# A change to a kernel

A Trainium2 kernel in raw Bass. Each change is traced through the code before it is run; then its result is given, and at the end why.

## The inputs

From the reference program:

~~~python
D_MODEL = 1024
BATCH = 1
SEQ = 256
DEPTH = 1
DEC_BATCH = 8
DEC_SEQ = 8
PAST_LEN = 2048
PAGE_SIZE = 128
HEAD_DIM = 64
MIX_WIDTH = D_MODEL
CONV_CH = MIX_WIDTH // 4
CONV_K = 31
NSA_HEADS = MIX_WIDTH // 2 // HEAD_DIM
NSA_KV_HEADS = max(1, NSA_HEADS // 4)
GQA_GROUP = NSA_HEADS // NSA_KV_HEADS
CMP_BLOCK = 64
SEL_BLOCK = 64
N_SEL = 16
WINDOW = 512
Q_BLOCK = 64
FORCE_SCORE = 1e4
RET_HEADS = MIX_WIDTH // 4 // HEAD_DIM
RET_CHUNK = 128
N_EXPERTS = 32
TOP_K = 4
D_FF = D_MODEL
SWIGLU_LIMIT = 7.0
SWIGLU_ALPHA = 1.702
MOE_BLOCK = 128
PLE_DIM = 256
DEEPNORM_ALPHA = (2 * DEPTH) ** 0.25
DEEPNORM_BETA = (8 * DEPTH) ** -0.25
LN_EPS = 1e-5
NEG_INF = -1e30
TINY = 1e-30
COL_CONV = 2 * CONV_CH
COL_Q = NSA_HEADS * HEAD_DIM
COL_KV = 6 * NSA_KV_HEADS * HEAD_DIM
COL_GATE = 3 * NSA_HEADS
COL_RET = 4 * RET_HEADS * HEAD_DIM
IN_COLS = COL_CONV + COL_Q + COL_KV + COL_GATE + COL_RET
kernel_name = 'hybrid_conv_nsa_retention_moe_decoder_step'
~~~

The reference program's inputs, by name, type and shape:

~~~text
x_prompt: float32 [1, 256, 1024]
x_sample: float32 [8, 8, 1024]
p_prompt: float32 [1, 1, 256, 256]
p_sample: float32 [1, 8, 8, 256]
cache_nsa_kv: float32 [1, 160, 128, 4, 2, 64]
cache_win_kv: float32 [1, 8, 512, 2, 2, 64]
state_ret: float32 [1, 8, 4, 64, 64]
state_conv: float32 [1, 8, 30, 256]
page_table: int32 [8, 16]
w_in: float32 [1, 1024, 2840]
w_out: float32 [1, 1024, 1024]
conv_w: float32 [1, 31, 256]
conv_b: float32 [1, 256]
conv_ln_g: float32 [1, 256]
conv_ln_b: float32 [1, 256]
ret_norm_g: float32 [1, 256]
ln1_g: float32 [1, 1024]
ln1_b: float32 [1, 1024]
w_router: float32 [1, 1024, 32]
b_router: float32 [1, 32]
w_up: float32 [1, 32, 1024, 2048]
b_up: float32 [1, 32, 2048]
w_down: float32 [1, 32, 1024, 1024]
b_down: float32 [1, 32, 1024]
w_ple: float32 [1, 256, 1024]
w_plg: float32 [1, 1024, 1024]
ln2_g: float32 [1, 1024]
ln2_b: float32 [1, 1024]
~~~

## The kernel

This version passes the check below. Parts that the changes do not touch are left out, as marked.

~~~python
import math
F = 4
D, NPR, NB, TS = 1024, 256, 8, 8
NSM = NB * TS
NT = NPR + NSM
KT = D // 128
HD, HEADS, KV, GQ = 64, 8, 2, 4
PAST, PAGE = 2048, 128
NPG = PAST // PAGE
WIN = 512
RH, CC, CK = 4, 256, 31
NE, TOPK, FF, PLE = 32, 4, 1024, 256
CAP = 128
ROUNDS = -(-NT // CAP)
ALPHA = 2 ** 0.25
EPS, TINY, NEG = 1e-5, 1e-30, -1e30
LIMIT, SALPHA = 7.0, 1.702
MT = [128, 128, 64]
TQ, TCK, TSK, TWK, TRQ, TRK, TA, TG, TCV, TSV, TWV, TGATE, TRV, TRG = 0, 4, 5, 6, 7, 9, 11, 13, 15, 16, 17, 18, 19, 21
NTILE = 23
def const_layout():
    sizes = dict(ident=128, lower=128, ones=128, headsum=128, iota=128, kdec=RH, kdec_s=RH,
# ... lines 23 to 27 left out
        at = 0
# ... lines 29 to 33 left out
def constants():
# ... lines 35 to 37 left out
    def put(name, a):
        a = np.asarray(a, np.float64).reshape(a.shape[0], -1)
        o, w = lay[name]
        c = retention if name in late else early
        assert a.shape[1] == w, (name, a.shape, w)
        c[:a.shape[0], o:o + w] = a.astype(np.float32)
# ... lines 44 to 50 left out
    put("iota", np.tile(np.arange(128.0), (128, 1)))
# ... lines 52 to 55 left out
    ds = q[None, :] - q[:, None]
# ... lines 57 to 74 left out
    for k in range(4):
        ok = (q[None, :] // 8 == (2 * k + b2)[:, None]) & ((q % 8)[None, :] <= t[:, None])
        new.append(np.tile(np.where(ok, -slope[:, None] * (t[:, None] - (q % 8)[None, :]), NEG), (1, 2)))
# ... lines 78 to 122 left out
def build(nc, A, O):
# ... lines 124 to 127 left out
    ALU, ACT, AX = mybir.AluOpType, mybir.ActivationFunctionType, mybir.AxisListType.X
    MUL, ADD, SUB, MAXOP = ALU.mult, ALU.add, ALU.subtract, ALU.max
    JOB = jobs()
    LAY, NCONST, NLATE, LATE = const_layout()
    TE, VE, SE, GE = nc.tensor, nc.vector, nc.scalar, nc.gpsimd
    ctx = ExitStack()
    with ctx:
        def sem(name):
            return ctx.enter_context(nc.semaphore(name))
        def many(name, n):
            return [sem(f"{name}{k}") for k in range(n)]
        SLOT = 2048
        YCOLS = 2 * D + 3 * 128
        SIZE = 52960 - 8 * SLOT - YCOLS
        with nc.sbuf_tensor("early", [128, 8 * SLOT], f32) as early_part, nc.sbuf_tensor("early_rows", [128, YCOLS], f32) as early_rows:
            pass
        w_hi = ctx.enter_context(nc.sbuf_tensor("w_hi", [128, 3, SLOT], f32r))
        w_lo = ctx.enter_context(nc.sbuf_tensor("w_lo", [128, 3, SLOT], f32r))
        x_split = ctx.enter_context(nc.sbuf_tensor("x_split", [128, 4, 8 * CAP], f32r))
        y_split = ctx.enter_context(nc.sbuf_tensor("y_split", [128, YCOLS], f32r))
        arena = ctx.enter_context(nc.sbuf_tensor("arena", [128, SIZE], f32))
        page_ids = ctx.enter_context(nc.sbuf_tensor("page_ids", [1, NB * NPG], i32))
        items_i = ctx.enter_context(nc.sbuf_tensor("items_i", [1, 1], i32))
        top_i = ctx.enter_context(nc.sbuf_tensor("top_i", [128, 3, 8], u32))
        conv_w = ctx.enter_context(nc.sbuf_tensor("conv_w", [128, 2, CK + 1], f32))
        psum = ctx.enter_context(nc.psum_tensor("psum", [128, 8, 512], f32))
        def split(a, dims):
            if len(dims) == 1:
                return a
            names = "abcd"[:len(dims)]
            return a.rearrange(f"p ({' '.join(names)}) -> p {' '.join(names)}",
                               **{x: d for x, d in zip(names, dims)})
        class Cut:
            def __init__(self, at, end, of=None):
                self.at, self.end, self.of = at, end, arena if of is None else of
            def take(self, *dims):
                a = self.of[:, self.at:self.at + math.prod(dims)]
                self.at += math.prod(dims)
                assert self.at <= self.end, (dims, self.at, self.end)
                return split(a, dims)
# ... lines 168 to 174 left out
        sel_slot = [slots01[:, 0], slots01[:, 1], slots23[:, 0], slots23[:, 1]]
# ... lines 176 to 185 left out
        def const(name, *dims):
            o, n = LAY[name]
            return split((late_sb if name in LATE else early_sb)[:, o:o + n], dims or (n,))
# ... lines 189 to 198 left out
        win = xc.take(4, 2, 512)
        PT = xc.take(22, 128)
        assert xc.at <= X0 + 3072 + 4096
        xc.at = X0 + 3072 + 4096
# ... lines 203 to 226 left out
        conv_t = Cut(C0 - NPR, C0).take(NPR)
# ... lines 228 to 234 left out
        NI = ROUNDS * NE
# ... lines 236 to 238 left out
        r1 = ec.take(8)
        stats2, mv2, rstd2 = ec.take(2, 6), ec.take(2), ec.take(1)
        slot_no, slot_fold, turner, turn_fold, few = ec.take(CAP), ec.take(CAP), ec.take(128), ec.take(128), ec.take(NI + 8)
        P, PG, PGT = ec.take(3, CAP), ec.take(3, CAP), ec.take(384)
# ... lines 243 to 245 left out
        act_sb = Cut(U0 + 6 * D, C0).take(8, CAP)
        chunk_in = [arena[:, k * SLOT:(k + 1) * SLOT] for k in range(4)] + [arena[:, R0:R0 + SLOT], arena[:, M0:M0 + SLOT]]
        assert SLOT <= KT * NT and SLOT == 2 * D
        many_i = page_ids
        bdn = hu[:, 0:D]
        sg = hu[:, D:2 * D]
        GTs = PGT[:, 0:NT]
        assert ec.at <= SIZE
        y_hi, y_lo = y_split[:, 0:D], y_split[:, D:2 * D]
        PT01 = y_split[:, 2 * D:].rearrange("p (m n) -> p m n", m=3)
        x_hi, x_lo, act_hi, act_lo = (x_split[:, k].rearrange("p (k n) -> p k n", k=8) for k in range(4))
        bank_full, bank_free = many("bank_full", 8), many("bank_free", 8)
        const_in, late_in, x_in, ids_in = sem("const_in"), sem("late_in"), sem("x_in"), sem("ids_in")
        w_in_here, cmp_here, sel_here = many("w_in_here", 4), many("cmp_here", 2), many("sel_here", 4)
        batch_means = sem("batch_means")
        conv_in, vec_in, wout_in, plg_in, ple_in = sem("conv_in"), sem("vec_in"), sem("wout_in"), sem("plg_in"), sem("ple_in")
        sin_in, xrow_in, ln1_in, ln2_in, moe_in = sem("sin_in"), sem("xrow_in"), sem("ln1_in"), sem("ln2_in"), sem("moe_in")
# ... lines 263 to 275 left out
        w_here, hi_ready, lo_ready, lo_ready2, chunk_used = many("w_here", 6), sem("hi_ready"), sem("lo_ready"), sem("lo_ready2"), sem("chunk_used")
# ... lines 277 to 283 left out
        rows_out, states_out, wincopy_out, conv_out = sem("rows_out"), sem("states_out"), sem("wincopy_out"), sem("conv_out")
        dve_step, act_step, pool_step, dve_loop, dve_tail = sem("dve_step"), sem("act_step"), sem("pool_step"), sem("dve_loop"), sem("dve_tail")
        def bank(job):
            return JOB[job] % 8
        def ps(job):
            return psum[:, bank(job), :]
        def full(eng, job):
            eng.wait_ge(bank_full[bank(job)], JOB[job] // 8 + 1)
        def freed(eng, job):
            eng.wait_ge(bank_free[bank(job)], JOB[job] // 8 + 1)
        def open_bank(pe, job):
            if JOB[job] >= 8:
                pe.wait_ge(bank_free[bank(job)], JOB[job] // 8)
        def steps(eng, s, start=0):
            n = [0]
            def seen(ins):
                n[0] += 1
                ins.then_inc(s, 1)
                eng.wait_ge(s, start + n[0])
            seen.count = n
            return seen
        DVE_COLS = 5 * SLOT // 8
        CONV_STEPS = 2 * 2 * (1 + 2 * (CK - 1))
        NSLOPE = [-(2.0 ** -(hh + 1)) for hh in range(HEADS)]
        block = ctx.enter_context(nc.Block())
        @block.sync
        def _(sp):
            sp.dma_start(page_ids[:, :], A["page_table"]).then_inc(ids_in, 16)
            page_regs = [sp.alloc_register(f"page{n}") for n in range(4)]
            def page_value(reg):
                return sp.snap(reg, min_val=0, max_val=A["pages"].shape[0] - 1)
            def page_loads(b, dst, part, here):
                with sp.Fori(0, NPG // 4) as k:
                    sp.load(page_regs, page_ids[0:1, bass.ds(k * 4 + b * NPG, 4)])
                    pages = [page_value(reg) for reg in page_regs]
                    for n, page in enumerate(pages):
                        sp.dma_start(dst[:, bass.ds(k * 1024 + n * 256, 256)],
                                     A["pages"][bass.ds(page, 1), :, part * 256:part * 256 + 256].rearrange("a p n -> (a p) n")).then_inc(here, 16)
            def cmp_load(b):
                if b >= 2:
                    sp.wait_ge(batch_means, b - 1)
                page_loads(b, cmp_slot[:, b % 2].rearrange("p a b c -> p (a b c)"), 0, cmp_here[b % 2])
            def sel_load(b):
                if b >= 4:
                    full(sp, ("o", (b - 4) // 2))
                elif b == 3:
                    full(sp, ("proj", NTILE - 1))
                page_loads(b, sel_slot[b % 4].rearrange("p a b c -> p (a b c)"), 1, sel_here[b % 4])
                sp.dma_start(win[:, b % 4], A["windows"][b]).then_inc(sel_here[b % 4], 16)
            sp.dma_start(early_sb, A["early"]).then_inc(const_in, 16)
            sp.wait_ge(ids_in, 16)
            for b in (0, 1):
                cmp_load(b)
            for b in (0, 1):
                sel_load(b)
            for b in range(2, NB):
                cmp_load(b)
            for b in (2, 3):
                sel_load(b)
            sp.wait_ge(batch_means, NB)
            sp.dma_start(late_sb, A["late"]).then_inc(late_in, 16)
            sp.dma_start(s_in, A["state_ret"]).then_inc(sin_in, 16)
            sp.dma_start(w_ple, A["w_ple"]).then_inc(ple_in, 16)
            for b in range(4, NB):
                sel_load(b)
            full(sp, ("o", 2))
            sp.dma_start(w_out, A["w_out"]).then_inc(wout_in, 16)
            full(sp, ("o", 3))
# ... lines 352 to 366 left out
            def weights(e, c):
                if c < 8:
                    dst, src = chunk_in[c % 6], up[e, c] if isinstance(e, int) else up[bass.ds(e, 1), c].rearrange("e p n -> (e p) n")
                else:
                    dst = chunk_in[c % 6].rearrange("p (a n) -> p a n", a=2)
                    src = down[e, c - 8] if isinstance(e, int) else down[bass.ds(e, 1), c - 8].rearrange("e p a n -> (e p) a n")
                sp.dma_start(dst, src).then_inc(w_here[c % 6], 16)
            full(sp, ("wo", 2, 1))
            for c in range(4):
# ... lines 376 to 379 left out
            weights(0, 5)
            def item_loads(i, e, e_next):
                for c in range(6, 18):
                    sp.wait_ge(lo_ready, i * 12 + (c + 1))
                    sp.wait_ge(lo_ready2, i * 12 + (c + 1))
                    weights(e if c < 12 else e_next, c % 12)
            sp.wait_ge(items_ready, 1)
            n_items = sp.value_load(items_i[0:1, 0:1], min_val=NE, max_val=NI)
            with sp.Fori(0, ROUNDS) as r:
                with sp.If(n_items > r * NE):
                    with sp.Fori(0, NE - 1) as e:
                        item_loads(r * NE + e, e, e + 1)
                    item_loads(r * NE + (NE - 1), NE - 1, 0)
# ... lines 393 to 395 left out
        def _(pe):
            def mm(out, lhsT, rhs, start, stop):
                return TE.matmul(out, lhsT, rhs, start=start, stop=stop, skip_group_check=True)
            def turn(out, in_):
                return TE.transpose(out, in_, ident[0:in_.shape[0], 0:in_.shape[0]])
            def close(ins, job):
                ins.then_inc(bank_full[bank(job)], 1)
            def tok(m):
                return slice(m * 128, m * 128 + MT[m])
            pe.wait_ge(x_in, 16)
            for j in range(NTILE):
                job = ("proj", j)
                open_bank(pe, job)
                pe.wait_ge(w_in_here[j % 4], 16 * (j // 4 + 1))
                for k in range(KT):
                    last = mm(ps(job)[:, 0:NT], w_in[:, j % 4, k], xT[:, k], k == 0, k == KT - 1)
# ... lines 412 to 415 left out
            for m in range(3):
                for what, tiles in (("rowsA", (TCK, TCV, TSK, TSV)), ("rowsB", (TWK, TWV, TGATE)),
# ... lines 418 to 420 left out
                    for n, t in enumerate(tiles):
                        K = 24 if t == TGATE else 128
# ... lines 423 to 432 left out
            def sample_cmp(p):
                job = ("sc", p)
                open_bank(pe, job)
                for b2 in range(2):
                    last = mm(ps(job)[half[b2], 0:32], Qbd[:, 2 * p + b2], cm[:, 2 * p + b2, 0], True, True)
                close(last, job)
            def sample_values(p):
                job = ("vc", p)
                open_bank(pe, job)
                for b2 in range(2):
                    last = turn(ps(job)[0:32, b2 * 128:b2 * 128 + 128], cm[:, 2 * p + b2, 1])
                close(last, job)
            def sample_importance(p):
                job = ("imp", p)
                open_bank(pe, job)
                pe.wait_ge(pcm_ready, p + 1)
                close(mm(ps(job)[:, 0:32], const("headsum"), pcm, True, True), job)
            def sample_scores(p):
                for c in range(6):
                    job = ("sw", p, c)
                    open_bank(pe, job)
                    for b2 in range(2):
                        b = 2 * p + b2
                        pe.wait_ge(sel_here[b % 4], 16 * 17 * (b // 4 + 1))
                        if c == 0:
                            last = mm(ps(job)[half[b2], :], Qbd[:, b], win[:, b % 4, 0], True, True)
                        elif c == 1:
                            mm(ps(job)[half[b2], 0:64], Qbd[:, b], uT[:, TWK, NPR:NT], True, True)
                            last = mm(ps(job)[half[b2], 64:128], Qbd[:, b], uT[:, TSK, NPR:NT], True, True)
                        else:
                            q = 4 * (c - 2)
                            last = mm(ps(job)[half[b2], :], Qbd[:, b], sel_slot[b % 4][:, q:q + 4, 0], True, True)
                    close(last, job)
            def sample_output(p, b2):
                job, cols, b = ("o", p), half[b2], 2 * p + b2
                out = ps(job)[:, cols]
                mm(out, vcr[0:32, b2], PT[0:32, 21, cols], True, False)
                for t in range(21):
                    v = (win[:, b % 4, 1, t * 128:t * 128 + 128] if t < 4 else
                         Vnew if t == 4 else sel_slot[b % 4][:, t - 5, 1])
                    last = mm(out, v, PT[:, t, cols], False, t == 20)
                return last
# ... lines 475 to 478 left out
            for p in range(4):
                for q in range(6):
                    job = ("pt", p, q)
                    open_bank(pe, job)
                    pe.wait_ge(s_scaled, 2 * p + (1 if q == 0 else 2))
                    if q < 5:
                        for k in range(4):
# ... lines 486 to 509 left out
            def prompt_scores(qi, hh):
                i, g = hh % 4, hh // 4
                gp = slice(g * 64, g * 64 + 64)
                Kq = 128 * (qi + 1)
                job = ("ps", qi, hh)
                open_bank(pe, job)
                q = uT[gp, TQ + i, qi * 128:qi * 128 + 128]
                mm(ps(job)[:, 0:Kq], q, uT[gp, TSK, 0:Kq], True, True)
                close(mm(ps(job)[:, 256:256 + Kq], q, uT[gp, TWK, 0:Kq], True, True), job)
# ... lines 519 to 536 left out
            def prompt_turn(n):
                qi, i = n // 4, n % 4
                for g in range(2):
                    m = 2 * n + g
                    job = ("ppt", qi, i + 4 * g)
                    open_bank(pe, job)
                    pe.wait_ge(p_scaled, m + 1)
                    for b2 in range(2):
                        for k in range(qi + 1):
                            c = (b2 * (qi + 1) + k) * 128
                            last = turn(ps(job)[:, c:c + 128], Sp[:, m % 4, b2, k * 128:k * 128 + 128])
                    close(last, job)
# ... lines 549 to 575 left out
            def head(hh):
                return slice((hh % 2) * 64, (hh % 2) * 64 + 64)
            for c in range(3):
                M = MT[c]
# ... lines 580 to 707 left out
            def gather(i1):
                pe.wait_ge(P_ready, i1)
                for k in range(KT):
                    for m in range(3):
                        last = mm(psum[:, 6 + k // 4, (k % 4) * CAP:(k % 4 + 1) * CAP], h[0:MT[m], m, k * 128:k * 128 + 128],
                                  P[0:MT[m], m], m == 0, m == 2)
                last.then_inc(gathered, 1)
            def scatter(i, m):
                if m == 0:
                    pe.wait_ge(y_ready, i + 1)
                    pe.wait_ge(ylo_ready, i + 1)
                    pe.wait_ge(PT_ready, i + 1)
                if m == 2:
                    pe.wait_ge(added, i * 3 + 1)
                for c in range(2):
                    out = psum[:, (6, 4, 6)[m] + c, :]
                    mm(out, PT01[:, m], y_hi[:, c * 512:c * 512 + 512], True, False)
                    last = mm(out, PT01[:, m], y_lo[:, c * 512:c * 512 + 512], False, True)
                last.then_inc(scattered, 1)
            def turn_hidden(i, half_):
                pe.wait_ge(hu_ready, i * 4 + (2 * half_ + 2))
                for s in range(2):
                    for j in range(4 * half_, 4 * half_ + 4):
                        cols = hu[:, 2 * j * 128 + s:2 * (j + 1) * 128:2]
                        last = mm(psum[:, 2 * half_ + s, (j % 4) * CAP:(j % 4 + 1) * CAP], cols, turner, True, True)
                last.then_inc(hu_turned, 1)
            def up_product(i, passes):
                pe.wait_ge(xg_ready, i + 1)
                pe.wait_ge(xlo_ready, i + 1)
                for k in range(KT):
                    pe.wait_ge(hi_ready, i * 12 + (k + 1))
                    for n_pass, (x, w) in enumerate(passes):
                        for n in range(4):
                            if w is w_lo and n == 0:
                                pe.wait_ge(lo_ready, i * 12 + (k + 7))
                            if w is w_lo and n == DVE_COLS // 512:
                                pe.wait_ge(lo_ready2, i * 12 + (k + 7))
                            final = k == KT - 1 and n_pass == len(passes) - 1
                            last = mm(psum[0:CAP, n, :], x[:, k], w[:, k % 3, n * 512:n * 512 + 512], k == 0 and n_pass == 0, final)
                            if final and n < 3:
                                last.then_inc(up_done, 1)
                    last.then_inc(chunk_used, 1)
            def down_product(i, passes):
                pe.wait_ge(PGT_ready, i + 1)
                pe.wait_ge(PT_ready, i + 2)
                for q in range(4):
                    ch = 8 + q
                    if q % 2 == 0:
                        pe.wait_ge(act_hi_ready, i * 2 + (q // 2 + 1))
                        pe.wait_ge(act_lo_ready, i * 2 + (q // 2 + 1))
                    pe.wait_ge(hi_ready, i * 12 + (ch + 1))
                    for n_pass, (x, w) in enumerate(passes):
                        for a, c in ((0, 0), (0, 1), (1, 0), (1, 1)):
                            at = a * D + c * 512
                            if w is w_lo and at == 0:
                                pe.wait_ge(lo_ready, i * 12 + (ch + 7))
                            if w is w_lo and at == DVE_COLS // 512 * 512:
                                pe.wait_ge(lo_ready2, i * 12 + (ch + 7))
                            last = mm(psum[0:CAP, 4 + c, :], x[:, 2 * q + a], w[:, ch % 3, at:at + 512],
                                      q == 0 and n_pass == 0 and a == 0, q == 3 and n_pass == len(passes) - 1 and a == 1)
                    last.then_inc(chunk_used, 1)
            gather(1)
            n_ready = items_ready
            pe.wait_ge(n_ready, 1)
            n_items = pe.value_load(items_i[0:1, 0:1], min_val=NE, max_val=NI)
            with pe.Fori(0, ROUNDS) as r:
                with pe.If(n_items > r * NE):
                    with pe.Fori(0, NE) as e:
                        i = r * NE + e
                        many_slots = pe.value_load(many_i[0:1, bass.ds(i, 1)], min_val=0, max_val=1)
                        with pe.If(many_slots > 0):
                            up_product(i, ((x_hi, w_hi), (x_lo, w_hi), (x_hi, w_lo)))
# ... lines 780 to 800 left out
        def _(act):
            seen = steps(act, act_step)
            def root(n, v):
                act.wait_ge(var_ready, n + 1)
                SE.activation(v, v, ACT.Sqrt).then_inc(std_ready, 1)
            def take(job, *pairs):
                full(act, job)
                for dst, src in pairs:
                    last = SE.activation(dst, src, ACT.Copy)
                last.then_inc(bank_free[bank(job)], 1)
            def tile_load(j):
                act.dma_start(w_in[:, j % 4], A["w_in"][j]).then_inc(w_in_here[j % 4], 16)
            act.dma_start(xT, A["xT"]).then_inc(x_in, 16)
            for j in range(4):
                tile_load(j)
# ... lines 816 to 819 left out
            for j in range(NTILE):
                full(act, ("proj", j))
                scale = 0.125 if j in (TQ, TQ + 1, TQ + 2, TQ + 3, TRK, TRK + 1) else 1.0
                SE.activation(uT[:, j], ps(("proj", j))[:, 0:NT], ACT.Copy, scale=scale).then_inc(bank_free[bank(("proj", j))], 1)
                if j + 4 < NTILE:
                    tile_load(j + 4)
# ... lines 826 to 828 left out
            for m in range(3):
                M = MT[m]
# ... lines 831 to 841 left out
            def exp_s(p, n):
                a, b = ((0, 576), (576, 2688))[n]
                act.wait_ge(s_max, 2 * p + n + 1)
                SE.activation(S[:, a:b], S[:, a:b], ACT.Exp, bias=nmx[:, n + 1:n + 2],
                              accum_out=sums[:, n + 1:n + 2]).then_inc(s_exp, 1)
            def scale_s(p, n):
                a, b = ((0, 576), (576, 2688))[n]
                act.wait_ge(s_fac, 2 * p + n + 1)
                SE.activation(S[:, a:b], S[:, a:b], ACT.Copy, scale=fac[:, n + 1:n + 2]).then_inc(s_scaled, 1)
# ... lines 851 to 866 left out
            def soften(m):
                Kq = 128 * (m // 8 + 1)
                for b2 in range(2):
                    act.wait_ge(p_max, 2 * m + b2 + 1)
                    SE.activation(Sp[:, m % 4, b2, 0:Kq], Sp[:, m % 4, b2, 0:Kq], ACT.Exp, bias=nmxp[:, m % 4, b2:b2 + 1],
                                  accum_out=sump[:, m % 4, b2:b2 + 1]).then_inc(p_exp, 1)
            def scale_p(m):
                act.wait_ge(p_fac, m + 1)
                Kq = 128 * (m // 8 + 1)
                for b2 in range(2):
                    last = SE.activation(Sp[:, m % 4, b2, 0:Kq], Sp[:, m % 4, b2, 0:Kq], ACT.Copy, scale=facp[:, m % 4, b2:b2 + 1])
                last.then_inc(p_scaled, 1)
# ... lines 879 to 898 left out
            for m in range(3):
                act.wait_ge(convn_in, m + 1)
                M = MT[m]
# ... lines 902 to 904 left out
            for m in range(3):
                M = MT[m]
                act.wait_ge(top_ready, m + 1)
                SE.activation(g4[0:M, 0:4], top8[0:M, 0:4], ACT.Exp, bias=r1[0:M, 0:1], accum_out=r1[0:M, 1:2]).then_inc(top_exp, 1)
            for m in range(3):
                M = MT[m]
# ... lines 911 to 916 left out
            def gathered_copy(i1):
                act.wait_ge(gathered, i1)
                SE.activation(x_hi.rearrange("p (a k) n -> p a (k n)", a=2), psum[:, 6:8, :], ACT.Copy).then_inc(xg_ready, 1)
            def high(i, c):
                act.wait_ge(w_here[c % 6], i * 32 + (c // 6 * 16 + 16))
                act.wait_ge(chunk_used, i * 12 + (c + 1))
                SE.activation(w_hi[:, c % 3], chunk_in[c % 6], ACT.Copy).then_inc(hi_ready, 1)
            act.wait_ge(states_out, 32)
            act.wait_ge(rows_out, 16 * 13)
# ... lines 926 to 964 left out
        def _(dve):
            seen = steps(dve, dve_step)
            def take(job, *pairs):
                full(dve, job)
                for dst, src in pairs:
                    last = VE.tensor_copy(dst, src)
                last.then_inc(bank_free[bank(job)], 1)
                freed(dve, job)
            roots = [0]
            def inverse_root(seen, out, var):
                roots[0] += 1
                VE.tensor_scalar(out, var, EPS, None, ADD).then_inc(var_ready, 1)
                dve.wait_ge(std_ready, roots[0])
                seen(VE.reciprocal(out, out))
            def normed(seen, src, dst, n, width, mvt, stt, rs):
                for k in range(n):
                    w = width // n
                    seen(VE.bn_stats(stt[:, k], src[:, k * w:(k + 1) * w]))
                seen(VE.bn_aggr(mvt, stt[:, 0:n]))
                inverse_root(seen, rs, mvt[:, 1:2])
                seen(VE.tensor_scalar(dst, src, mvt[:, 0:1], rs, SUB, MUL))
# ... lines 986 to 988 left out
            def cache_means(b):
                dve.wait_ge(cmp_here[b % 2], 16 * NPG * (b // 2 + 1))
                for kind in range(2):
                    last = VE.tensor_reduce(cm[:, b, kind].rearrange("p (a b) -> p a b", b=2),
                                            cmp_slot[:, b % 2, :, kind].rearrange("p a (b s) -> p a b s", b=2), AX, ADD)
                seen(last)
                VE.tensor_scalar(cm[:, b], cm[:, b], 1.0 / 64, None, MUL).then_inc(batch_means, 1)
# ... lines 996 to 1010 left out
            for m in range(3):
                M = MT[m]
# ... lines 1013 to 1083 left out
            def factor(p, n):
                dve.wait_ge(s_exp, 2 * p + n + 1)
                f = fac[:, n + 1:n + 2]
                seen(VE.tensor_scalar(f, sums[:, n + 1:n + 2], TINY, None, MAXOP))
                seen(VE.reciprocal(f, f))
                VE.tensor_scalar(f, f, gs[:, p, 2 - n:3 - n], None, MUL).then_inc(s_fac, 1)
# ... lines 1090 to 1127 left out
            def prompt_factor(n):
                qi, hh = n // 8, (n % 8) // 2 + 4 * (n % 2)
                dve.wait_ge(p_exp, 2 * n + 2)
                f = facp[:, n % 4]
                seen(VE.tensor_scalar(f, sump[:, n % 4], TINY, None, MAXOP))
                seen(VE.reciprocal(f, f))
                VE.tensor_tensor(f, f, gsig[:, qi, 3 * hh + 1:3 * hh + 3], MUL).then_inc(p_fac, 1)
# ... lines 1135 to 1145 left out
            seen(VE.tensor_scalar(mc8, mc8, -1e29, None, MAXOP))
            VE.tensor_tensor(pcs, pcs, mc8.unsqueeze(2).to_broadcast([128, 16, 4]), SUB).then_inc(pc_max, 1)
            prompt_scores(0)
            prompt_scores(1)
# ... lines 1150 to 1176 left out
            def heads(a):
                return a.rearrange("p (h e) -> p h e", h=RH)
            def weigh(c, decay):
                M = MT[c]
                for z in range(2):
                    job = ("att", c, z)
                    full(dve, job)
                    VE.tensor_tensor(attT[0:M, z::2, 0:M], ps(job)[0:M].rearrange("p (h e) -> p h e", h=RH)[:, z::2, 0:M],
                                     decay[0:M, z::2], MUL).then_inc(bank_free[bank(job)], 1)
            def take_ro(c):
                M = MT[c]
                for z in range(2):
                    job = ("ro", c, z)
                    take(job, (heads(retR[0:M, c])[:, z::2], heads(ps(job)[0:M, 0:256])[:, z::2]))
# ... lines 1191 to 1234 left out
            for m in range(3):
                M = MT[m]
# ... lines 1237 to 1252 left out
            for m in range(3):
                M = MT[m]
# ... lines 1255 to 1258 left out
            for m in range(3):
                M = MT[m]
# ... lines 1261 to 1270 left out
            for m in range(3):
                M = MT[m]
# ... lines 1273 to 1283 left out
            for m in range(3):
                for c in range(2):
                    job = ("hT", m, c)
                    M = MT[m]
                    take(job, (hT[:, 4 * c:4 * c + 4, m * 128:m * 128 + M], ps(job).rearrange("p (k n) -> p k n", k=4)[:, :, 0:M]))
            dve.wait_ge(moe_in, 16 * 5)
            for m in range(3):
# ... lines 1291 to 1296 left out
                seen(VE.tensor_copy(idxf[0:M], top_i[0:M, m, :]))
                VE.tensor_scalar(r1[0:M, 0:1], top8[0:M, 0:1], -1.0, None, MUL).then_inc(top_ready, 1)
                seen(VE.memset(Mk[0:M, m], 0.0))
                seen(VE.memset(G[0:M, m], 0.0))
# ... lines 1301 to 1312 left out
            for m in range(3):
                M = MT[m]
# ... lines 1315 to 1347 left out
            seen(VE.tensor_scalar(turn_fold[:, 64:128], ident[:, 0:64], -1.0, None, MUL))
            VE.tensor_reduce(r1[:, 3:4], ps(job)[:, 0:NE], AX, MAXOP).then_inc(bank_free[bank(job)], 1)
            freed(dve, job)
            seen(VE.tensor_scalar(lg[:, 0:ROUNDS], const("iota")[:, 0:ROUNDS], float(CAP), r1[:, 3:4], MUL, ALU.is_lt))
            seen(VE.tensor_reduce(r1[:, 4:5], lg[:, 0:ROUNDS], AX, ADD))
            seen(VE.tensor_scalar(r1[:, 4:5], r1[:, 4:5], float(NE), None, MUL))
            VE.tensor_copy(items_i[0:1, 0:1], r1[0:1, 4:5]).then_inc(items_ready, 1)
            take(("GT",), (GTs[0:NE], ps(("GT",))[0:NE, 0:NT]))
            for m in range(3):
                M = MT[m]
# ... lines 1358 to 1363 left out
            def choose(out, i, gated, m):
                M = MT[m]
                rank = rank_all[0:M, m, bass.ds(i, 1)]
                if gated:
                    return VE.tensor_scalar(out[0:M, m], slot_no[0:M], rank, gate_all[0:M, m, bass.ds(i, 1)], ALU.is_equal, MUL)
                return VE.tensor_scalar(out[0:M, m], slot_no[0:M], rank, None, ALU.is_equal)
            def number_slots(seen, i):
                seen(VE.scalar_tensor_tensor(out=slot_no, in0=slot_fold, scalar=few[:, bass.ds(i, 1)], in1=const("iota"), op0=MUL, op1=ADD))
            number_slots(seen, 0)
            for m in range(3):
# ... lines 1374 to 1377 left out
            VE.memset(y_hi.bitcast(f32), 0.0).then_inc(y_ready, 1)
            VE.memset(PT01.bitcast(f32), 0.0).then_inc(PT_ready, 1)
            VE.memset(r1[:, 6:7], 0.0).then_inc(chunk_used, 3)
            VE.memset(r1[:, 7:8], 0.0).then_inc(lo_ready, 6)
            def low(i, c):
                dve.wait_ge(hi_ready, i * 12 + (c + 1))
                VE.tensor_tensor(w_lo[:, c % 3, 0:DVE_COLS], chunk_in[c % 6][:, 0:DVE_COLS], w_hi[:, c % 3, 0:DVE_COLS].bitcast(f32), SUB)\
                    .then_inc(lo_ready, 1)
            def low_parts(x, hi, lo, many_slots, hi_there, count, ready):
                with dve.If(many_slots > 0):
                    dve.wait_ge(hi_there, count)
                    VE.tensor_tensor(lo, x, hi.bitcast(f32), SUB).then_inc(ready, 1)
                with dve.If(many_slots < 1):
                    dve.wait_ge(hi_there, count)
                    VE.tensor_tensor(hi[:, :, CAP // 2:], x[:, :, CAP // 2:], hi[:, :, CAP // 2:].bitcast(f32), SUB).then_inc(ready, 1)
            def gathered_low(i1, many_slots):
                low_parts(psum[:, 6:8, :].rearrange("p a (k n) -> p (a k) n", n=CAP), x_hi, x_lo, many_slots,
                          xg_ready, i1, xlo_ready)
            def weighted_low(i):
                dve.wait_ge(y_ready, i + 1)
                VE.scalar_tensor_tensor(out=y_lo.rearrange("p (c n) -> p c n", c=2), in0=psum[:, 4:6, :], scalar=gate_col,
                                        in1=y_hi.rearrange("p (c n) -> p c n", c=2).bitcast(f32), op0=MUL, op1=SUB).then_inc(ylo_ready, 1)
            for c in range(3):
                low(0, c)
# ... lines 1402 to 1404 left out
            LINKS = 10
            def add_item(i, m):
                dve.wait_ge(scattered, i * 3 + (m + 1))
                a = acc[0:MT[m], m].rearrange("p (c n) -> p c n", c=2)
                at = (6, 4, 6)[m]
                VE.tensor_tensor(a, a, psum[0:MT[m], at:at + 2, :], ADD).then_inc(added, 1)
            with dve.Fori(0, ROUNDS) as r:
                with dve.If(n_items > r * NE):
                    with dve.Fori(0, NE) as e:
# ... lines 1414 to 1437 left out
                        def gate_part(half_):
                            js = slice(4 * half_, 4 * half_ + 4)
                            dve.wait_ge(hu_turned, i * 2 + (half_ + 1))
                            lseen(VE.tensor_tensor(gg[:, js], psum[:, 2 * half_, :].rearrange("p (j n) -> p j n", j=4),
                                                   bias[:, 0, js].unsqueeze(2).to_broadcast([128, 4, CAP]), ADD))
                            VE.tensor_scalar(gg[:, js], gg[:, js], LIMIT, None, ALU.min).then_inc(g_ready, 1)
                        def up_part(half_):
                            js = slice(4 * half_, 4 * half_ + 4)
                            lseen(VE.tensor_tensor(uu[:, js], psum[:, 2 * half_ + 1, :].rearrange("p (j n) -> p j n", j=4),
                                                   bias[:, 1, js].unsqueeze(2).to_broadcast([128, 4, CAP]), ADD))
                            lseen(VE.tensor_scalar(uu[:, js], uu[:, js], LIMIT, -LIMIT, ALU.min, MAXOP))
                            lseen(VE.scalar_tensor_tensor(out=uu[:, js], in0=uu[:, js], scalar=1.0, in1=gg[:, js], op0=ADD, op1=MUL))
                            dve.wait_ge(e_ready, i * 2 + (half_ + 1))
                            VE.tensor_tensor(act_sb[:, js], uu[:, js], act_sb[:, js], MUL).then_inc(act_ready, 1)
                        def hidden_low(half_):
                            js = slice(4 * half_, 4 * half_ + 4)
                            low_parts(act_sb[:, js], act_hi[:, js], act_lo[:, js], many_here,
                                      act_hi_ready, i * 2 + (half_ + 1), act_lo_ready)
# ... lines 1456 to 1463 left out
                        up_part(1)
                        hidden_low(1)
                        gathered_low(i + 2, many_next)
                        for c in range(10, 15):
                            low(i, c)
                        assert lseen.count[0] == LINKS
            weighted_low(n_items)
# ... lines 1471 to 1475 left out
            for m in range(3):
                M = MT[m]
# ... lines 1478 to 1481 left out
        @block.gpsimd
        def _(pool):
            seen = steps(pool, pool_step)
            pool.dma_start(O["win_s"][:, 0:WIN - TS], A["cache_win"][:, TS:WIN]).then_inc(wincopy_out, 16)
            pool.wait_ge(conv_in, 48)
            pool.wait_ge(conv_ready, 1)
            full(pool, ("rowsC", 2))
            for k in range(2):
                parts = [(convY[:, k, 0:NPR], conv_t, lambda t, k=k: convP[:, k, t:t + NPR]),
                         (convY[:, k, NPR:NT].rearrange("p (b t) -> p b t", t=TS),
                          conv_t[:, 0:NSM].rearrange("p (b t) -> p b t", t=TS), lambda t, k=k: convS[:, k, :, t:t + TS])]
                for dst, tmp, src in parts:
                    seen(GE.tensor_scalar(dst, src(0), conv_w[:, k, 0:1], conv_w[:, k, CK:CK + 1], MUL, ADD))
                    for t in range(1, CK):
                        seen(GE.tensor_scalar(tmp, src(t), conv_w[:, k, t:t + 1], None, MUL))
                        seen(GE.tensor_tensor(dst, dst, tmp, ADD))
            pool.dma_start(O["conv_p"], convP[:, :, NPR:NPR + CK - 1]).then_inc(conv_out, 16)
            for k in range(2):
                pool.dma_start(O["conv_s"][:, k], convS[:, k, :, TS:TS + CK - 1]).then_inc(conv_out, 16)
            for m in range(3):
                for w in ("rowsA", "rowsB"):
                    freed(pool, (w, m))
            for m in range(2):
                pool.dma_start(O["nsa_p"][m * 128:m * 128 + 128], kvR[:, m, 0:4]).then_inc(rows_out, 16)
                pool.dma_start(O["win_p"][m * 128:m * 128 + 128], kvR[:, m, 4:6]).then_inc(rows_out, 16)
            pool.dma_start(O["nsa_s"], kvR[0:64, 2, 0:4]).then_inc(rows_out, 16)
            for b in range(NB):
                rows = kvR[b * TS:(b + 1) * TS, 2, 4:6].rearrange("p a b -> p (a b)")
                pool.dma_start(O["win_s"][b, WIN - TS:WIN], rows).then_inc(rows_out, 16)
            freed(pool, ("rS", 1))
            pool.dma_start(O["ret_p"], S2).then_inc(states_out, 16)
            freed(pool, ("rS_s", 0))
            freed(pool, ("rS_s", 1))
            pool.dma_start(O["ret_s"], s_in).then_inc(states_out, 16)
            GE.memset(conv_t[:, NPR - 1:NPR], 0.0).then_inc(lo_ready2, 6)
            def low(i, c):
                pool.wait_ge(hi_ready, i * 12 + (c + 1))
                GE.tensor_tensor(w_lo[:, c % 3, DVE_COLS:], chunk_in[c % 6][:, DVE_COLS:], w_hi[:, c % 3, DVE_COLS:].bitcast(f32), SUB)\
                    .then_inc(lo_ready2, 1)
            for c in range(3):
                low(0, c)
            pool.wait_ge(items_ready, 1)
            n_items = pool.value_load(items_i[0:1, 0:1], min_val=NE, max_val=NI)
            with pool.Fori(0, ROUNDS) as r:
                with pool.If(n_items > r * NE):
                    with pool.Fori(0, NE) as e:
                        for c in range(3, 15):
                            low(r * NE + e, c)
            for m in range(3):
                pool.wait_ge(y_out, m + 1)
                pool.dma_start(O["y"][m * 128:m * 128 + MT[m]], acc[0:MT[m], m]).then_inc(y_stored, 16)
            pool.wait_ge(conv_out, 48)
            pool.wait_ge(wincopy_out, 16)
            pool.wait_ge(rows_out, 16 * 13)
            pool.wait_ge(states_out, 32)
            pool.wait_ge(y_stored, 48)
    return nc
def lay_out(x):
    import numpy as np
    c = np.ascontiguousarray
    a = {k: np.asarray(v) for k, v in x.items()}
# ... lines 1543 to 1545 left out
    at = {}
    o = 0
    for name, n in (("a", 256), ("g", 256), ("q", 512), ("kv", 768), ("gate", 24), ("rq", 256), ("rk", 256), ("rv", 256), ("rg", 256)):
        at[name] = w[:, o:o + n]
# ... lines 1550 to 1558 left out
    pages = np.stack([cache[:, :, 0].transpose(0, 2, 1), cache[:, :, 1].transpose(0, 2, 1),
                      cache[:, :, 2].transpose(0, 2, 1), cache[:, :, 3]], 2)
    wk = a["cache_win_kv"][0].reshape(NB, WIN, 2, 128)
    windows = np.stack([wk[:, :, 0].transpose(0, 2, 1),
                        wk[:, :, 1].reshape(NB, 4, 128, 128).transpose(0, 2, 1, 3).reshape(NB, 128, 512)], 2)
# ... lines 1564 to 1566 left out
    def ktiles(m):
        return m.reshape(-1, 128, m.shape[1]).transpose(1, 0, 2)
    def spread(v):
        return np.broadcast_to(v, (128,) + v.shape)
# ... lines 1571 to 1574 left out
        windows=windows, cache_win=wk.reshape(NB, WIN, 256), page_table=a["page_table"].reshape(1, -1),
# ... lines 1576 to 1585 left out
OUTPUTS = dict(y=(NT, D), nsa_p=(NPR, 4, 128), nsa_s=(NSM, 4, 128), win_p=(NPR, 2, 128), win_s=(NB, WIN, 256),
               ret_p=(128, 2, 64), ret_s=(128, 2, NB, 64), conv_p=(128, 2, CK - 1), conv_s=(128, 2, NB, CK - 1))
def kernel(**inputs):
# ... lines 1589 to 1594 left out
    A = {k: nc.dram_tensor(f"in_{k}", v.shape, mybir.dt.from_np(v.dtype), kind="ExternalInput").ap() for k, v in arrays.items()}
    O = {k: nc.dram_tensor(f"out_{k}", s, mybir.dt.float32, kind="ExternalOutput").ap() for k, s in OUTPUTS.items()}
# ... lines 1597 to 1608 left out
~~~

## The check

Each version is built for the chip and then run in the instruction-level simulator with its race detector on. The run must end, and the outputs must be finite and agree with the reference within bounds. A version can fail by a data race, a semaphore race, a deadlock, NaN or inf, wrong values, a read of memory that it has not written, or a refusal by the build. The simulator fills memory that was never written with NaN and refuses most reads of bytes that still belong to an earlier tile.

## Change 1, to the kernel above

~~~diff
--- before.py
+++ after.py
@@ -256,7 +256,7 @@
         x_hi, x_lo, act_hi, act_lo = (x_split[:, k].rearrange("p (k n) -> p k n", k=8) for k in range(4))
         bank_full, bank_free = many("bank_full", 8), many("bank_free", 8)
         const_in, late_in, x_in, ids_in = sem("const_in"), sem("late_in"), sem("x_in"), sem("ids_in")
-        w_in_here, cmp_here, sel_here = many("w_in_here", 4), many("cmp_here", 2), many("sel_here", 4)
+        w_in_here, cmp_here, sel_here = many("w_in_here", 4), many("cmp_here", 2), many("sel_here", NB)
         batch_means = sem("batch_means")
         conv_in, vec_in, wout_in, plg_in, ple_in = sem("conv_in"), sem("vec_in"), sem("wout_in"), sem("plg_in"), sem("ple_in")
         sin_in, xrow_in, ln1_in, ln2_in, moe_in = sem("sin_in"), sem("xrow_in"), sem("ln1_in"), sem("ln2_in"), sem("moe_in")
@@ -303,49 +303,48 @@
             seen.count = n
             return seen
         DVE_COLS = 5 * SLOT // 8
+        POOL_CHUNK = 10
         CONV_STEPS = 2 * 2 * (1 + 2 * (CK - 1))
         NSLOPE = [-(2.0 ** -(hh + 1)) for hh in range(HEADS)]
         block = ctx.enter_context(nc.Block())
+        def page_loader(eng):
+            regs = [eng.alloc_register(f"page{n}") for n in range(4)]
+            def page_loads(b, dst, part, here):
+                with eng.Fori(0, NPG // 4) as k:
+                    eng.load(regs, page_ids[0:1, bass.ds(k * 4 + b * NPG, 4)])
+                    pages = [eng.snap(reg, min_val=0, max_val=A["pages"].shape[0] - 1) for reg in regs]
+                    for n, page in enumerate(pages):
+                        eng.dma_start(dst[:, bass.ds(k * 1024 + n * 256, 256)],
+                                      A["pages"][bass.ds(page, 1), :, part * 256:part * 256 + 256].rearrange("a p n -> (a p) n"))\
+                            .then_inc(here, 16)
+            return page_loads
+        def sel_load(eng, page_loads, b):
+            if b >= 4:
+                full(eng, ("o", (b - 4) // 2))
+            elif b == 3:
+                full(eng, ("proj", NTILE - 1))
+            page_loads(b, sel_slot[b % 4].rearrange("p a b c -> p (a b c)"), 1, sel_here[b])
+            eng.dma_start(win[:, b % 4], A["windows"][b]).then_inc(sel_here[b], 16)
         @block.sync
         def _(sp):
             sp.dma_start(page_ids[:, :], A["page_table"]).then_inc(ids_in, 16)
-            page_regs = [sp.alloc_register(f"page{n}") for n in range(4)]
-            def page_value(reg):
-                return sp.snap(reg, min_val=0, max_val=A["pages"].shape[0] - 1)
-            def page_loads(b, dst, part, here):
-                with sp.Fori(0, NPG // 4) as k:
-                    sp.load(page_regs, page_ids[0:1, bass.ds(k * 4 + b * NPG, 4)])
-                    pages = [page_value(reg) for reg in page_regs]
-                    for n, page in enumerate(pages):
-                        sp.dma_start(dst[:, bass.ds(k * 1024 + n * 256, 256)],
-                                     A["pages"][bass.ds(page, 1), :, part * 256:part * 256 + 256].rearrange("a p n -> (a p) n")).then_inc(here, 16)
+            page_loads = page_loader(sp)
             def cmp_load(b):
                 if b >= 2:
                     sp.wait_ge(batch_means, b - 1)
                 page_loads(b, cmp_slot[:, b % 2].rearrange("p a b c -> p (a b c)"), 0, cmp_here[b % 2])
-            def sel_load(b):
-                if b >= 4:
-                    full(sp, ("o", (b - 4) // 2))
-                elif b == 3:
-                    full(sp, ("proj", NTILE - 1))
-                page_loads(b, sel_slot[b % 4].rearrange("p a b c -> p (a b c)"), 1, sel_here[b % 4])
-                sp.dma_start(win[:, b % 4], A["windows"][b]).then_inc(sel_here[b % 4], 16)
+            sp.wait_ge(ids_in, 16)
+            sp.wait_ge(x_in, 16)
+            sp.wait_ge(w_in_here[0], 16)
             sp.dma_start(early_sb, A["early"]).then_inc(const_in, 16)
-            sp.wait_ge(ids_in, 16)
-            for b in (0, 1):
+            for b in range(NB):
                 cmp_load(b)
-            for b in (0, 1):
-                sel_load(b)
-            for b in range(2, NB):
-                cmp_load(b)
-            for b in (2, 3):
-                sel_load(b)
             sp.wait_ge(batch_means, NB)
             sp.dma_start(late_sb, A["late"]).then_inc(late_in, 16)
             sp.dma_start(s_in, A["state_ret"]).then_inc(sin_in, 16)
             sp.dma_start(w_ple, A["w_ple"]).then_inc(ple_in, 16)
             for b in range(4, NB):
-                sel_load(b)
+                sel_load(sp, page_loads, b)
             full(sp, ("o", 2))
             sp.dma_start(w_out, A["w_out"]).then_inc(wout_in, 16)
             full(sp, ("o", 3))
@@ -380,8 +379,9 @@
             weights(0, 5)
             def item_loads(i, e, e_next):
                 for c in range(6, 18):
-                    sp.wait_ge(lo_ready, i * 12 + (c + 1))
-                    sp.wait_ge(lo_ready2, i * 12 + (c + 1))
+                    if c - 6 != POOL_CHUNK:
+                        sp.wait_ge(lo_ready, i * 12 + (c - 5))
+                    sp.wait_ge(lo_ready2, i * 12 + (c - 5))
                     weights(e if c < 12 else e_next, c % 12)
             sp.wait_ge(items_ready, 1)
             n_items = sp.value_load(items_i[0:1, 0:1], min_val=NE, max_val=NI)
@@ -453,7 +453,7 @@
                     open_bank(pe, job)
                     for b2 in range(2):
                         b = 2 * p + b2
-                        pe.wait_ge(sel_here[b % 4], 16 * 17 * (b // 4 + 1))
+                        pe.wait_ge(sel_here[b], 16 * (NPG + 1))
                         if c == 0:
                             last = mm(ps(job)[half[b2], :], Qbd[:, b], win[:, b % 4, 0], True, True)
                         elif c == 1:
@@ -739,9 +739,9 @@
                     for n_pass, (x, w) in enumerate(passes):
                         for n in range(4):
                             if w is w_lo and n == 0:
-                                pe.wait_ge(lo_ready, i * 12 + (k + 7))
+                                pe.wait_ge(lo_ready, i * 12 + (k + 1))
                             if w is w_lo and n == DVE_COLS // 512:
-                                pe.wait_ge(lo_ready2, i * 12 + (k + 7))
+                                pe.wait_ge(lo_ready2, i * 12 + (k + 1))
                             final = k == KT - 1 and n_pass == len(passes) - 1
                             last = mm(psum[0:CAP, n, :], x[:, k], w[:, k % 3, n * 512:n * 512 + 512], k == 0 and n_pass == 0, final)
                             if final and n < 3:
@@ -759,10 +759,10 @@
                     for n_pass, (x, w) in enumerate(passes):
                         for a, c in ((0, 0), (0, 1), (1, 0), (1, 1)):
                             at = a * D + c * 512
-                            if w is w_lo and at == 0:
-                                pe.wait_ge(lo_ready, i * 12 + (ch + 7))
-                            if w is w_lo and at == DVE_COLS // 512 * 512:
-                                pe.wait_ge(lo_ready2, i * 12 + (ch + 7))
+                            if w is w_lo and at == 0 and ch != POOL_CHUNK:
+                                pe.wait_ge(lo_ready, i * 12 + (ch + 1))
+                            if w is w_lo and at == (0 if ch == POOL_CHUNK else DVE_COLS // 512 * 512):
+                                pe.wait_ge(lo_ready2, i * 12 + (ch + 1))
                             last = mm(psum[0:CAP, 4 + c, :], x[:, 2 * q + a], w[:, ch % 3, at:at + 512],
                                       q == 0 and n_pass == 0 and a == 0, q == 3 and n_pass == len(passes) - 1 and a == 1)
                     last.then_inc(chunk_used, 1)
@@ -1378,11 +1378,10 @@
             VE.memset(y_hi.bitcast(f32), 0.0).then_inc(y_ready, 1)
             VE.memset(PT01.bitcast(f32), 0.0).then_inc(PT_ready, 1)
             VE.memset(r1[:, 6:7], 0.0).then_inc(chunk_used, 3)
-            VE.memset(r1[:, 7:8], 0.0).then_inc(lo_ready, 6)
             def low(i, c):
                 dve.wait_ge(hi_ready, i * 12 + (c + 1))
                 VE.tensor_tensor(w_lo[:, c % 3, 0:DVE_COLS], chunk_in[c % 6][:, 0:DVE_COLS], w_hi[:, c % 3, 0:DVE_COLS].bitcast(f32), SUB)\
-                    .then_inc(lo_ready, 1)
+                    .then_inc(lo_ready, 2 if c == POOL_CHUNK + 1 else 1)
             def low_parts(x, hi, lo, many_slots, hi_there, count, ready):
                 with dve.If(many_slots > 0):
                     dve.wait_ge(hi_there, count)
@@ -1464,7 +1463,7 @@
                         up_part(1)
                         hidden_low(1)
                         gathered_low(i + 2, many_next)
-                        for c in range(10, 15):
+                        for c in range(11, 15):
                             low(i, c)
                         assert lseen.count[0] == LINKS
             weighted_low(n_items)
@@ -1482,7 +1481,11 @@
         @block.gpsimd
         def _(pool):
             seen = steps(pool, pool_step)
-            pool.dma_start(O["win_s"][:, 0:WIN - TS], A["cache_win"][:, TS:WIN]).then_inc(wincopy_out, 16)
+            pool.wait_ge(ids_in, 16)
+            pool.wait_ge(x_in, 16)
+            page_loads = page_loader(pool)
+            for b in range(4):
+                sel_load(pool, page_loads, b)
             pool.wait_ge(conv_in, 48)
             pool.wait_ge(conv_ready, 1)
             full(pool, ("rowsC", 2))
@@ -1498,6 +1501,7 @@
             pool.dma_start(O["conv_p"], convP[:, :, NPR:NPR + CK - 1]).then_inc(conv_out, 16)
             for k in range(2):
                 pool.dma_start(O["conv_s"][:, k], convS[:, k, :, TS:TS + CK - 1]).then_inc(conv_out, 16)
+            pool.dma_start(O["win_s"][:, 0:WIN - TS], A["cache_win"][:, TS:WIN]).then_inc(wincopy_out, 16)
             for m in range(3):
                 for w in ("rowsA", "rowsB"):
                     freed(pool, (w, m))
@@ -1513,10 +1517,9 @@
             freed(pool, ("rS_s", 0))
             freed(pool, ("rS_s", 1))
             pool.dma_start(O["ret_s"], s_in).then_inc(states_out, 16)
-            GE.memset(conv_t[:, NPR - 1:NPR], 0.0).then_inc(lo_ready2, 6)
-            def low(i, c):
+            def low(i, c, start=DVE_COLS):
                 pool.wait_ge(hi_ready, i * 12 + (c + 1))
-                GE.tensor_tensor(w_lo[:, c % 3, DVE_COLS:], chunk_in[c % 6][:, DVE_COLS:], w_hi[:, c % 3, DVE_COLS:].bitcast(f32), SUB)\
+                GE.tensor_tensor(w_lo[:, c % 3, start:], chunk_in[c % 6][:, start:], w_hi[:, c % 3, start:].bitcast(f32), SUB)\
                     .then_inc(lo_ready2, 1)
             for c in range(3):
                 low(0, c)
@@ -1525,8 +1528,12 @@
             with pool.Fori(0, ROUNDS) as r:
                 with pool.If(n_items > r * NE):
                     with pool.Fori(0, NE) as e:
-                        for c in range(3, 15):
-                            low(r * NE + e, c)
+                        i = r * NE + e
+                        for c in range(3, 10):
+                            low(i, c)
+                        low(i, POOL_CHUNK, 0)
+                        for c in range(11, 15):
+                            low(i, c)
             for m in range(3):
                 pool.wait_ge(y_out, m + 1)
                 pool.dma_start(O["y"][m * 128:m * 128 + MT[m]], acc[0:MT[m], m]).then_inc(y_stored, 16)
~~~

### Trace

1. Hunks in order.
- `sel_here` grows from 4 to `NB` = 8 semaphores.
- `POOL_CHUNK = 10` is new. The page loader and `sel_load` become shared functions taking an engine.
- Sync: `early_sb` now follows waits on `ids_in`, `x_in` and `w_in_here[0]`. All `cmp_load` run in a row, and `sel_load` 0 to 3 leave this queue.
- `item_loads`: thresholds fall by 6, and the `lo_ready` wait is dropped for chunk 10.
- PE: `sel_here[b]` against 272. The `lo_ready`/`lo_ready2` thresholds fall by 6, with a special case for chunk 10.
- DVE: the `lo_ready` memset of 6 goes, chunk 11 increments by 2, and the last range starts at 11.
- Pool: loads `sel` 0 to 3 first, the `win_s` copy moves later, the `lo_ready2` memset goes, and `low` on chunk 10 covers all columns.

2. `sel_here`. `page_loads` has 4 trips of 4 DMAs, so 16 × 16 = 256, and `win` adds 16, for 272. PE waits `16 * (NPG + 1)` = 272. Each index is loaded once, by one queue: 0 to 3 by Pool, 4 to 7 by Sync. 272 therefore means all 17 transfers landed. For b=5 the old count was 544 on `sel_here[1]`; it is now 272 on `sel_here[5]`.

3. Slot reuse across two queues. Can Sync's load of b=4 overtake Pool's load of b=0? `full(eng, ("o", (b - 4) // 2))` waits for the output of pair 0. That comes after PE's waits on `sel_here[0]` and `sel_here[1]` and after its reads of both slots. For b=7 it is ("o", 1), behind `sel_here[3]`. The PE chain orders the writes.

4. Pool's early loads of b=2 and 3. Previously they followed `cmp_load(7)`, hence `batch_means` ≥ 6. At that point `cmp_load(6)` and `cmp_load(7)` could still be filling both `cmp_slot` halves, so slots 2 and 3 cannot share bytes with `cmp_slot`. b=3 keeps `full(eng, ("proj", NTILE - 1))`. b=2 had no projection wait on its own line before either. The definitions of `slots23` and `w_in` are left out, so whether DVE's progress to `batch_means` 6 protected anything else is not decided by a printed line. `win` starts its cut with 4 × 1024 columns, and only `win[:, 3]` passes column 3072, the offset named in `X0 + 3072 + 4096`. That fits a projection wait on b=3 alone.

5. Registers and ids on Pool. Pool waits `ids_in` ≥ 16 before `eng.load`, and the registers are allocated per engine. `many_i = page_ids` is overwritten later by DVE. Could Pool still be reading it? Each load feeds DMAs whose completion PE waits for through `sel_here[0..3]`. The scores, and then DVE's MoE section, follow that, so the write comes after. The page DMAs are f32 to f32 into SBUF, which the Trainium skill's DMA page allows from GpSimd (software descriptor generation).

6. Does Pool block something it needs? It waits `x_in` (ACT's first DMA), then proj 22. Bank 22 % 8 = 6 depends on PE, on ACT, and on `w_in` loads issued by ACT; no printed line among these waits on Pool. Then come `conv_in`, `conv_ready` and rowsC, as before. Sync supplies `cmp_slot` independently, so DVE can advance. No cycle appears.

7. Sync's new waits. `x_in` and `w_in_here[0]` come from ACT DMAs that are issued before any printed ACT wait. The second increment of `w_in_here[0]` (j=4) is issued only after `full(act, ("proj", 0))`, and PE reached 16 before that. So 16 can be reached only by the j=0 transfer. `const_in` arrives later, but the projections use only `w_in` and `xT`.

8. Waits that left Sync. Removing `sel_load(3)` takes `full(sp, ("proj", NTILE - 1))` from ahead of the `late_sb`, `s_in` and `w_ple` loads. Do these overwrite projection inputs? The wait directly before them, `sp.wait_ge(batch_means, NB)`, says that `cmp_slot` has been consumed, consistent with them living there. Their placements are left out, so this stays a residual risk and not a finding.

9. `lo_ready` by hand. At i=0, chunks 0 to 9 give 1 to 10. Chunk 10 adds nothing on DVE, and chunk 11 adds 2, giving 12. Chunks 12, 13, 14 (next item's 0 to 2) give 13, 14, 15. In total 7 + 2 + 3 = 12 per trip. PE's `k + 1` is 1 to 8; ch 8 and 9 want 9 and 10; ch 11 wants 12, reached only by chunk 11's increment. For i=1, chunk 0 wants 13. The left-out DVE lines must hold chunks 3 to 9, since the old last range began at 10. A multiple increment from one instruction is also used by the kept `then_inc(chunk_used, 3)`.

10. `lo_ready2`. Pool does 3 + (7 + 1 + 4) per trip, one increment each, so chunk c gives i*12 + c + 1. PE at ch 10 waits for 11 at `at == 0`, before any `w_lo` columns. For other chunks the wait at 1024 precedes columns 1024 to 1535, which straddle 1280.

11. `w_lo[:, 1]` changing writer. Chunk 7's columns 0 to 1279 were written by DVE and read by PE after `lo_ready` 8. `high(i, 10)` waits `chunk_used` 11 = 3 + 8, so chunk 7 is consumed; `hi_ready` 11 then releases Pool. Afterwards DVE's `low(i, 13)` waits `hi_ready` 14, behind `chunk_used` 14, meaning chunk 10 is consumed after `lo_ready2` 11. Both directions close. `start=0` keeps all operands in SBUF with the same dtypes, legal for GpSimd.

12. `item_loads`. c=6 wants 1 and 1: chunk 0's low parts done on both engines, as the old 7 meant with its offset of 6. c=16 overwrites `chunk_in[4]`, holding chunk 10. Its readers are ACT and Pool only; `lo_ready2` 11 covers Pool, and Pool waited `hi_ready` 11, covering ACT. c=17 wants 12 and 12. Final trips follow the same arithmetic.

13. Deadlock in the item loop. DVE runs `gathered_low` before chunk 11 as before. Chunk 10 no longer waits behind it, which only loosens PE. Pool's order 3 to 14 follows `hi_ready`.

14. The removed memsets touched `r1[:, 7:8]` and the last `conv_t` column; no printed line reads either afterwards. The `win_s` copy still ends in `wincopy_out`, and its rows are disjoint from the tail rows.

15. Weighing. Counts, reuse chains and operands agree. The riskiest new access is Pool's full-width write of `w_lo[:, 1]`, closed by `act.wait_ge(chunk_used, i * 12 + (c + 1))` and PE's `lo_ready2` wait at column 0. What remains is unseen placement: lost incidental ordering for `late_sb`, `s_in`, `w_ple` and slot 2 would be a data race. A pass is the forecast.

Verdict before the run: it passes the check (chance of passing: 77 in 100).

### Result

The version passed the check.

## Why change 1 passed

A near version failed with a semaphore race:

~~~text
SemaphoreRace: DVE (I-5739) increments semaphore 187:lo_ready from 17 to 18 and is not ordered after SP (I-1402)'s wait for it >= 17, which can be met by Pool (I-6413) (incremented it to 17) and also by this update: on hardware the wait may pass after either.
~~~

From that version to this one (the hunks that bear on the fault; 8 others are left out):

~~~diff
--- before.py
+++ after.py
@@ -456,5 +454,5 @@
                     for b2 in range(2):
                         b = 2 * p + b2
-                        pe.wait_ge(sel_here[b % 4], 16 * 17 * (b // 4 + 1))
+                        pe.wait_ge(sel_here[b], 16 * (NPG + 1))
                         if c == 0:
                             last = mm(ps(job)[half[b2], :], Qbd[:, b], win[:, b % 4, 0], True, True)
@@ -1381,9 +1379,8 @@
             VE.memset(PT01.bitcast(f32), 0.0).then_inc(PT_ready, 1)
             VE.memset(r1[:, 6:7], 0.0).then_inc(chunk_used, 3)
-            VE.memset(r1[:, 7:8], 0.0).then_inc(lo_ready, 6)
             def low(i, c):
                 dve.wait_ge(hi_ready, i * 12 + (c + 1))
                 VE.tensor_tensor(w_lo[:, c % 3, 0:DVE_COLS], chunk_in[c % 6][:, 0:DVE_COLS], w_hi[:, c % 3, 0:DVE_COLS].bitcast(f32), SUB)\
-                    .then_inc(lo_ready, 1)
+                    .then_inc(lo_ready, 2 if c == POOL_CHUNK + 1 else 1)
             def low_parts(x, hi, lo, many_slots, hi_there, count, ready):
                 with dve.If(many_slots > 0):
@@ -1485,7 +1482,11 @@
         def _(pool):
             seen = steps(pool, pool_step)
+            pool.wait_ge(ids_in, 16)
+            pool.wait_ge(x_in, 16)
+            page_loads = page_loader(pool)
+            for b in range(4):
+                sel_load(pool, page_loads, b)
             pool.wait_ge(conv_in, 48)
             pool.wait_ge(conv_ready, 1)
-            pool.dma_start(O["win_s"][:, 0:WIN - TS], A["cache_win"][:, TS:WIN]).then_inc(wincopy_out, 16)
             full(pool, ("rowsC", 2))
             for k in range(2):
@@ -1531,9 +1532,5 @@
                         for c in range(3, 10):
                             low(i, c)
-                        pool.wait_ge(hi_ready, i * 12 + 11)
-                        pool.wait_ge(lo_ready, i * 12 + 16)
-                        GE.tensor_tensor(w_lo[:, 1, 0:DVE_COLS], chunk_in[4][:, 0:DVE_COLS], w_hi[:, 1, 0:DVE_COLS].bitcast(f32), SUB)\
-                            .then_inc(lo_ready, 1)
-                        low(i, 10)
+                        low(i, POOL_CHUNK, 0)
                         for c in range(11, 15):
                             low(i, c)
~~~

The delicate place is `lo_ready` around chunk 10, where the first `DVE_COLS` columns of the low part move from DVE to Pool. In this version only DVE increments `lo_ready`: chunks 0 to 9 bring it to 10, chunk 10 adds nothing, and `.then_inc(lo_ready, 2 if c == POOL_CHUNK + 1 else 1)` brings it to 12 at chunk 11. Pool signals chunk 10 through `lo_ready2` alone, and both readers follow: PE waits `lo_ready2` at column 0 when `ch == POOL_CHUNK`, and Sync skips `lo_ready` under `if c - 6 != POOL_CHUNK:`. Each wait on `lo_ready` can thus be met only by one engine's increments, in its queue order.

The near version had Pool do the first `DVE_COLS` columns as a separate instruction ending in `.then_inc(lo_ready, 1)`, after `pool.wait_ge(lo_ready, i * 12 + 16)`. With the initial 6, chunk 10 of item 0 was the increment from 16 to 17, as the message says of Pool. DVE's next one, from 17 to 18 (likely chunk 11 of item 0), was ordered neither after SP's wait for 17 nor after Pool's increment to 17, so either engine's update could satisfy that wait. The rule behind the message: an increment that a wait did not count, and that could stand in for one it counted, must be ordered after that wait or after the increments that it counted. Removing Pool's increment removes the second writer.

The trace in hindsight. The forecast was right. Steps 9 and 10 decided it: they recount `lo_ready` as DVE only and `lo_ready2` as Pool only, though the trace never names the single incrementer per semaphore as the guard. Steps 11 and 12 close the data side. Step 7's "before any printed ACT wait" holds for the initial loads, and its count of 16 stands. Steps 4, 8 and 9 leaned on left-out lines: placements of `slots23`, `late_sb`, `s_in` and `w_ple`, and DVE's chunks 3 to 9. The pass settles in the simulator the doubts of steps 4 and 8; on a chip, not run.

To carry over. When one share of a counted stream moves to another engine, check that every semaphore wait can still be met by one engine's compute increments only, or that each increment it does not count, and that could stand in for one it counts, is ordered after the wait or after the increments it counts, and that each reader of the moved share is ordered after the new engine's instruction (here by a wait on the new engine's semaphore), with the old count kept whole or its waits recounted.
